# A change to a kernel

A Trainium2 kernel in Tile. Each change is traced through the code before it is run; then its result is given, and at the end why.

## The inputs

From the reference program:

~~~python
D_MODEL = 1024
BATCH = 1
SEQ = 256
DEPTH = 1
N_MIXERS = 4
NORM_EPS = 1e-6
GLA_HEADS = 4
GLA_DK = D_MODEL // 2
GLA_DV = D_MODEL
GLA_RANK = 16
GLA_TAU = 16.0
GLA_CHUNK = 64
GLA_IN = 2 * GLA_DK + 2 * GLA_DV + GLA_RANK
RWKV_HEAD = 64
RWKV_HEADS = D_MODEL // RWKV_HEAD
RWKV_DECAY_RANK = 64
RWKV_A_RANK = 64
RWKV_GATE_RANK = 128
RWKV_GN_EPS = 64e-5
RWKV_SHIFT_MIXES = 6
SB_HEADS = 16
SB_HEAD_DIM = D_MODEL // SB_HEADS
SB_BLOCK = 128
ML_HEADS = 4
ML_DK = D_MODEL // 2
ML_DV = D_MODEL
ML_CHUNK = 64
ML_IN = 2 * ML_DK + 2 * ML_DV + 2 * ML_HEADS
FFN_DIM = 2816
CONV_WIDTH = 3
ATT_HEADS = 8
ATT_HEAD_DIM = 128
KV_LATENT = 256
IDX_HEADS = 8
IDX_DIM = 64
TOPK_MAX = 256
Q_BLOCK = 128
ATT_SCALE = ATT_HEAD_DIM ** -0.5
INDEX_SCALE = (IDX_HEADS ** -0.5) * (IDX_DIM ** -0.5)
DN_HEADS = 8
DN_DK = 128
DN_DV = 128
CONV_WIDTH_2 = 4
CHUNK = 64
N_GROUPS = 4
EXPERTS_PER_GROUP = 8
N_EXPERTS = N_GROUPS * EXPERTS_PER_GROUP
EXPERT_TOPK = 2
EXPERT_FF = 512
MOE_BLOCK = 128
def setup_inputs(seed=0):
    out = dict(first_inputs(seed))
    for name, value in second_inputs(seed + 1).items():
        if name != "x":
            out[name + "_2"] = value
    return out
def setup_inputs(seed=0):
    import zlib
    import numpy as np
    out = dict(_drawn_inputs(seed))
    spreads = {}
    factors = {'l0_gla_out_norm': 2.958,
     'l0_norm2': 2.858,
     'l0_ffn_conv_b': 2.822,
     'b_ada_2': 3.515,
     'kv_norm_g_2': 7.494,
     'dn_norm_g_2': 31.643}
    for name, (base, spread) in spreads.items():
        noise = np.random.default_rng([zlib.crc32(name.encode()), seed]).standard_normal(out[name].shape)
        drawn = base * np.exp(spread * noise) if base else spread * noise
        out[name] = jnp.asarray(drawn.astype(out[name].dtype))
    for name, factor in factors.items():
        out[name] = (out[name] * factor).astype(out[name].dtype)
    return out
~~~

## The kernel

This version passes the check below. Parts that the changes do not touch are left out, as marked.

~~~python
import itertools
from contextlib import ExitStack
import numpy as np
import concourse.bass as bass
import concourse.tile as tile
from concourse import mybir
F32 = mybir.dt.float32
F32R = mybir.dt.float32r
I32 = mybir.dt.int32
AF = mybir.ActivationFunctionType
ALU = mybir.AluOpType
AX = mybir.AxisListType.X
# ... lines 13 to 17 left out
CAP = 64
NRAW, NHI, NLO = 6, 4, 4
# ... lines 20 to 28 left out
    same = (s // 64) == (t // 64)
# ... lines 30 to 44 left out
    for tb in range(2):
# ... lines 46 to 55 left out
    return np.ascontiguousarray(np.concatenate(arrs, axis=1))
# ... lines 57 to 75 left out
def build(tc, I, out, dbg=None):
# ... lines 77 to 79 left out
def _build(ctx, tc, nc, I, out, dbg):
    pe, act, dve, pool = nc.tensor, nc.scalar, nc.vector, nc.gpsimd
    keep = ctx.enter_context(tc.tile_pool(name="keep", bufs=1))
    wp = ctx.enter_context(tc.tile_pool(name="wp", bufs=3))
    resp = ctx.enter_context(tc.tile_pool(name="resp", bufs=2))
    xsp = ctx.enter_context(tc.tile_pool(name="xsp", bufs=1))
    smp = ctx.enter_context(tc.tile_pool(name="smp", bufs=4))
    pm = ctx.enter_context(tc.tile_pool(name="pm", bufs=4, space=PSUM))
    ps = ctx.enter_context(tc.tile_pool(name="ps", bufs=4, space=PSUM))
# ... lines 89 to 92 left out
    def bank(pool_=None, name="bank"):
        p = ps if pool_ is None else pool_
        return p.tile([128, 512], F32, tag="b", name=name)
# ... lines 96 to 98 left out
    rp = rstk.enter_context(tc.tile_pool(name="early", bufs=1, side="right", reuse_waits="tile"))
# ... lines 100 to 119 left out
    def C(n):
        o, s = C_COLS[n]
        return cst[:, o:o + s] if o < N_KEEP else cst2[:, o - N_KEEP:o - N_KEEP + s]
# ... lines 123 to 128 left out
    ident = C("ident")
    def row(n, pl, eng=None, **kw):
        r = pl.tile([128, 1024], F32, name="row_" + n, **kw)
        i = R_NAMES.index(n)
        (eng or pool).dma_start(out=r, in_=I["rows"][i * 1024:(i + 1) * 1024].partition_broadcast(128))
# ... lines 134 to 136 left out
    def wload(src, kn, cn):
        raw = wp.tile([128, kn, cn], F32, tag="raw", name="raw", bufs=NRAW)
# ... lines 139 to 157 left out
        for ct in range(-(-ncols // 256)):
# ... lines 159 to 169 left out
    def linA_(xs, w, K, c0, sink, head=1, tail=1, fine=1):
        xh, xl = xs
        KT = K // 128
        for ct in range(2):
# ... lines 174 to 181 left out
            for i, (k0, kn) in enumerate(tiles):
                held.append((k0, kn) + wload(kslice(w, k0, kn, c0 + ct * 512, 512), kn, 512))
                last = i == len(tiles) - 1
# ... lines 185 to 188 left out
                for tb in range(2):
                    for c in range(n):
                        cs = slice(c * 512 // n, (c + 1) * 512 // n)
# ... lines 192 to 215 left out
    def xtile(slot, dt=F32, name="xt", shape=(8, 256)):
        return xsp.tile([128] + list(shape), dt, tag=f"x{slot}", name=name)
    def split_pair(h, l):
        return xtile(h, F32R, "xh"), xtile(l, F32R, "xl")
    def tsplit_block(src, tb, xs, scale=1.0, kqs=(0, 1)):
# ... lines 221 to 260 left out
    def norm_split(src, g, tmp, tb, xs, r):
        for c in range(2):
            cs = slice(c * 512, (c + 1) * 512)
# ... lines 264 to 271 left out
    for tb in range(2):
# ... lines 273 to 282 left out
    def ada(m, kk):
        raw = wp.tile([128, 1024], F32, tag="raw", name="raw_a", bufs=NRAW)
# ... lines 285 to 288 left out
        with tc.issue_after(lo_last[0]):
            cs = condT[:, kk:kk + 1]
# ... lines 291 to 344 left out
    def spread(src, n, ct, p=None):
# ... lines 346 to 351 left out
    def spread_to(out, src, n):
        for ct in range(2):
            act.activation(out=out[:, ct * 512:(ct + 1) * 512], in_=spread(src, n, ct), func=AF.Copy)
        return out
# ... lines 356 to 359 left out
    with gla:
# ... lines 361 to 390 left out
        for tb in range(2):
# ... lines 392 to 395 left out
        for tb in range(2):
# ... lines 397 to 420 left out
        ki, ke = en, ed
# ... lines 422 to 425 left out
        after = mm_last[0]
        scT = g4([2, 4, 128], "scT")
        ket = g4([2, 4, 128], "ket")
        for tb in range(2):
# ... lines 430 to 444 left out
        after = mm_last[0]
        S = [None] * 4
        og = []
        for tb in range(2):
            og.append(g4([1024], "og"))
            for h in range(4):
# ... lines 451 to 454 left out
                for half in range(2):
                    n = tb * 2 + half
                    rs = slice(half * 64, half * 64 + 64)
                    if n > 0:
                        pe.matmul(o[rs], lhsT=qd[:, h, n * 64:(n + 1) * 64], rhs=S[h], start=False, stop=True,
                                  skip_group_check=True)
# ... lines 461 to 473 left out
        for tb in range(2):
# ... lines 475 to 491 left out
    with tc.tile_pool(reuse_waits="tile", name="ffn", bufs=2) as fp:
# ... lines 493 to 503 left out
        for tb in range(2):
            xn = xn2[tb]
            act.activation(out=xn[:, c0], in_=xn[:, c0], func=AF.Identity, scale=r2[tb])
# ... lines 507 to 510 left out
        with tc.issue_after(pow_last[0]):
# ... lines 512 to 518 left out
        with tc.issue_after(iv):
# ... lines 520 to 523 left out
        def conv(p, c, ch, cw, cb, o):
            wv = V(cw).rearrange("p (j c) -> p j c", j=3)
            act.activation(out=o, in_=p[:, c], func=AF.Identity, scale=wv[:, 2, ch:ch + 1], bias=V(cb)[:, ch:ch + 1])
# ... lines 527 to 530 left out
        for i in range(11):
            gu = {}
            def sink(nm, cw, cb):
                def f(ct, p):
                    o = fp.tile([128, 2, 256], F32, tag=nm, name=nm)
                    for c in range(2):
                        conv(p, c, i * 2 + c, cw, cb, o[:, c])
                    gu[nm] = o
# ... lines 539 to 546 left out
            act.activation(out=hh[:, i * 2:i * 2 + 2], in_=g, func=AF.Copy)
            dve.tensor_tensor(out=hl[:, i * 2:i * 2 + 2], in0=g, in1=hh[:, i * 2:i * 2 + 2].bitcast(F32), op=ALU.subtract)
# ... lines 549 to 561 left out
        with tc.issue_after(lo_last[0]):
# ... lines 563 to 567 left out
        for tb in range(2):
# ... lines 569 to 583 left out
    x2 = xp
    with tc.issue_after(lo_last[0]):
        for tb in range(2):
            dve.scalar_tensor_tensor(out=x2[:, tb], in0=xp[:, tb], scalar=rx[tb], in1=x2r, op0=ALU.mult, op1=ALU.mult)
    tap("x2", x2)
    hst.close()
    adas.close()
    dstk = ExitStack()
    dst = dstk.enter_context(tc.tile_pool(reuse_waits="tile", name="second", bufs=1))
    dnk = ExitStack()
    dnp = dnk.enter_context(tc.tile_pool(reuse_waits="tile", name="dn", bufs=1))
    sbc = ExitStack()
# ... lines 596 to 603 left out
    def sink_g(t):
        def f(ct, tb, p):
            act.activation(out=t[:, tb, ct * 512:(ct + 1) * 512], in_=p, func=AF.Tanh, scale=0.5)
# ... lines 607 to 616 left out
    def sink_sm(ct, p):
        act.activation(out=kidx[0:64], in_=p[0:64, 0], func=AF.Copy)
        act.activation(out=smT[64:96], in_=p[64:96, 0], func=AF.Copy)
# ... lines 620 to 623 left out
    for tb in range(2):
        pe.transpose(p[:, tb * 32:tb * 32 + 32], smT[64:96, tb * 128:(tb + 1) * 128], ident[64:96, 64:96])
# ... lines 626 to 628 left out
    pv = p.rearrange("p (t c) -> p t c", t=2)
    for k0 in range(0, 8, 4):
        hi, lo = wload(kslice(w, k0, 4, 1024, 256), 4, 256)
        for tb in range(2):
            for k in range(4):
                ts = slice(tb * 128, (tb + 1) * 128)
                mm3(pv[:, tb], xsh[0][:, k0 + k, ts], xsh[1][:, k0 + k, ts], hi[:, k], lo[:, k], k0 + k + tb == 0, k0 + k == 7,
                    skip_group_check=True)
    for tb in range(2):
# ... lines 638 to 642 left out
    pv = p.rearrange("p (c t) -> p c t", c=2)
    for c in range(2):
        for tb in range(2):
            pe.transpose(pv[:, c, tb * 128:(tb + 1) * 128], kv[:, tb, c * 128:(c + 1) * 128], ident)
    act.activation(out=kvh, in_=pv, func=AF.Copy)
    dve.tensor_tensor(out=kvl, in0=pv, in1=kvh.bitcast(F32), op=ALU.subtract)
    qidx = q4(name="qidx")
    linB(xsh, w, 1280, 512, lambda ct, p: act.activation(out=qidx[:, ct * 2:ct * 2 + 2], in_=p, func=AF.Copy))
# ... lines 651 to 653 left out
    for tb in range(2):
        Sk = 128 * (tb + 1)
        acc = sb.tile([128, 256], F32, tag="iacc", name="iacc", bufs=2)
        for h in range(8):
            pr = slice((h % 2) * 64, (h % 2) * 64 + 64)
            p = bank()
            pe.matmul(p[:, :Sk], lhsT=qidx[pr, h // 2, tb * 128:(tb + 1) * 128], rhs=kidx[pr, :Sk], start=True, stop=True)
# ... lines 661 to 667 left out
        cau = C(f"cau{tb}")[:, :Sk]
# ... lines 669 to 681 left out
        mb.append(m)
    cqk.append(xtile(0, name="cqk1"))
    cvs = xtile(1, name="cvs")
    def dn_conv(hg, *others):
# ... lines 686 to 688 left out
        for i, (nm, base) in enumerate((("q", 0), ("k", 8), ("v", 16))):
            o = cv[nm]
            def sink(ct, p, i=i, o=o, base=base):
                wv = V("cvw").rearrange("p (j c) -> p j c", j=4)
                for c in range(2):
                    ch = base + hg * 4 + ct * 2 + c
                    oc = o[:, ct * 2 + c]
                    act.activation(out=oc, in_=p[:, c], func=AF.Copy, scale=wv[:, 3, ch:ch + 1])
# ... lines 697 to 705 left out
                for h in range(2):
                    for tb in range(2):
                        pe.transpose(h4(p)[:, h * 2 + tb], o2[:, h, tb * 128:(tb + 1) * 128], ident)
                jv = h4(junk()[:, :512])
                for h in range(2):
                    for tb in range(2):
                        act.activation(out=jv[:, h * 2 + tb], in_=h4(p)[:, h * 2 + tb], func=AF.Square, scale=128.0 ** 0.5 if i == 0 else 1.0,
                                       accum_out=ssq[:, i, tb, ct * 2 + h:ct * 2 + h + 1])
            convs.append(linB_(xsh, w, 1864 + (base + hg * 4) * 128, 512, sink))
# ... lines 715 to 727 left out
    act.activation(out=zb, in_=zb, func=AF.Exp, scale=-1.0)
    act.activation(out=zb, in_=zb, func=AF.Ln, bias=1.0)
    dve.scalar_tensor_tensor(out=gg, in0=za, scalar=0.0, in1=zb, op0=ALU.max, op1=ALU.add)
    ea = sb.tile([128, 8], F32, name="ea")
    with tc.issue_after(ia):
        act.activation(out=ea, in_=SV("alog"), func=AF.Exp)
    dve.scalar_tensor_tensor(out=gg, in0=gg, scalar=-1.0, in1=b8(ea), op0=ALU.mult, op1=ALU.mult)
    be = s16("be")
    act.activation(out=be, in_=bv, func=AF.Exp, scale=-1.0)
# ... lines 737 to 740 left out
    pv = p[:, 0:32].rearrange("p (t c) -> p t c", t=2)
    for tb in range(2):
        pe.matmul(pv[:, tb, 0:8], lhsT=C("u"), rhs=gg[:, tb], start=True, stop=True)
        pe.matmul(pv[:, tb, 8:16], lhsT=C("blk"), rhs=gg[:, tb], start=True, stop=True)
# ... lines 745 to 749 left out
    dve.tensor_tensor(out=eT, in0=GL, in1=G, op=ALU.subtract)
# ... lines 751 to 759 left out
    for n in range(2):
        dve.tensor_tensor(out=wgb[n], in0=wr, in1=gbt[:, n, :, None].to_broadcast([128, 8, 36]), op=ALU.mult)
        dve.tensor_reduce(out=wgs[:, n], in_=wgb[n].rearrange("p k c -> p c k"), op=ALU.add, axis=AX)
    pe.matmul(p[:, 0:72], lhsT=C("ones"), rhs=wgs.rearrange("p n c -> p (n c)"), start=True, stop=True)
    dve.tensor_copy(out=wst, in_=p[:, 0:72].rearrange("p (n c) -> p n c", n=2))
    sbc.close()
    sbc = ExitStack()
    sb = sbc.enter_context(tc.tile_pool(reuse_waits="tile", name="dnb", bufs=1))
    def dtile(shape, name, bufs=1):
        return sb.tile([128] + list(shape), F32, tag=name, name=name, bufs=bufs)
    def turned(src):
        p = bank()
        for h in range(4):
            pe.transpose(h4(p)[:, h], src[:, h:h + 1].to_broadcast([128, 128]), ident)
        return p
    def dn_prep_a(hg, cv, ssq):
# ... lines 776 to 793 left out
        for tb in range(2):
# ... lines 795 to 798 left out
            dve.tensor_tensor(out=dt, in0=h4(pg), in1=bc4(G[:, tb, hs]), op=ALU.subtract)
            dve.tensor_tensor(out=dt, in0=dt, in1=C("neg")[:, None, :].to_broadcast([128, 4, 128]), op=ALU.add)
# ... lines 801 to 826 left out
        dve.tensor_copy(out=W, in_=C("i16").rearrange("p (a b) -> p a b", a=16)[0:64])
        for i in range(1, 16):
            dve.tensor_tensor(out=tmp[:, 0:i, 0:i], in0=nB[:, 0:i, i:i + 1].to_broadcast([64, i, i]), in1=W[:, 0:i, 0:i], op=ALU.mult)
            dve.tensor_reduce(out=W[:, i, 0:i], in_=tmp[:, 0:i, 0:i].rearrange("p j c -> p c j"), op=ALU.add, axis=AX)
# ... lines 831 to 834 left out
    def dn_prep_b(hg, d, others, n):
# ... lines 836 to 842 left out
        for tb in range(2):
            ts = slice(tb * 128, (tb + 1) * 128)
            p = bank()
            for h in range(4):
                pe.transpose(h4(p)[:, h], ck[:, h, ts], ident)
# ... lines 848 to 850 left out
            for h in range(4):
                pe.transpose(h4(p)[:, h], cvv[:, h, ts], ident)
# ... lines 853 to 856 left out
        for tb in range(2):
            p = bank()
            for h in range(4):
                with tc.issue_after(mm_last[0]):
                    pe.transpose(h4(p)[:, h], Tm[:, tb, h], ident)
            act.activation(out=TT[:, tb], in_=h4(p), func=AF.Copy)
        for l in (4, 5):
# ... lines 864 to 868 left out
            for tb in range(2):
                am = dtile((4, 128), "am", 2)
                pool.tensor_tensor(out=am, in0=AT[:, tb], in1=C(f"m{l}")[:, None, :].to_broadcast([128, 4, 128]), op=ALU.mult)
                X = dtile((4, 128), "X", 2)
# ... lines 873 to 876 left out
                act.activation(out=hv(X, 0), in_=pb_(px), func=AF.Copy)
                Xs.append(X)
            for tb in range(2):
                X = Xs[tb]
# ... lines 881 to 883 left out
                if l < 5:
# ... lines 885 to 887 left out
                    dve.tensor_tensor(out=hv(Tm[:, tb], 0), in0=hv(Tm[:, tb], 0), in1=pb_(pt), op=ALU.subtract)
                dve.tensor_tensor(out=hv(TT[:, tb], 1), in0=hv(TT[:, tb], 1), in1=pb_(py), op=ALU.subtract)
        for tb in range(2):
# ... lines 891 to 893 left out
            act.activation(out=nwT[:, tb], in_=h4(p), func=AF.Copy, scale=-1.0)
        d.update(ktl=ktl, vb=vb, TT=TT, nwT=nwT)
    def dn_chunks(hg, d):
# ... lines 897 to 899 left out
        for n in range(4):
            tb, half = n // 2, n % 2
            rs = slice(half * 64, half * 64 + 64)
            if half == 0:
                vn = dtile((4, 128), "vn", 2)
                pov, pvv = h4(bank()), h4(bank())
                for h in range(4):
                    pe.matmul(pvv[:, h], lhsT=TT[:, tb, h], rhs=vb[:, tb, h], start=h == 0, stop=False, skip_group_check=True)
            if n > 0:
                for h in range(4):
                    pe.matmul(pvv[rs, h], lhsT=nwT[:, tb, h, rs], rhs=St[:, h], start=False, stop=True, skip_group_check=True)
            act.activation(out=vn[rs], in_=pvv[rs], func=AF.Copy)
# ... lines 912 to 921 left out
            def inter(start):
                for h in range(4):
                    pe.matmul(pov[rs, h], lhsT=qd[:, h, n * 64:(n + 1) * 64], rhs=St[:, h], start=start and h == 0, stop=False, skip_group_check=True)
            if tb == 1:
                inter(True)
            if half == 1:
                for h in range(4):
                    pe.matmul(pov[:, h], lhsT=qkT[:, tb, h], rhs=vn[:, h], start=tb == 0 and h == 0, stop=tb == 1, skip_group_check=True)
# ... lines 930 to 933 left out
            if half == 1:
# ... lines 935 to 939 left out
                dve.tensor_reduce(out=ms, in_=jv, op=ALU.add, axis=AX)
# ... lines 941 to 953 left out
    def sink_qa(ct, p):
        act.activation(out=qa[:, ct * 2:ct * 2 + 2], in_=p, func=AF.Copy)
    kth, vat = [], []
    def kv_():
        wuk, wuv = (I[n][0].rearrange("h (k p) d -> p (h k) d", p=128) for n in ("w_uk_2", "w_uv_2"))
        for hp in range(4):
            if hp % 2 == 0:
                hi, lo = wload(wuk[:, hp * 4:hp * 4 + 8], 8, 128)
                kth.append(dst.tile([128, 4, 256], F32, tag="qkT", name="kth", bufs=2))
# ... lines 963 to 969 left out
            act.activation(out=kth[hp // 2][:, (hp % 2) * 2:(hp % 2) * 2 + 2], in_=pv, func=AF.Copy)
            yield
        vt = xtile(2, name="vat", shape=(2, 1024))
        vat.extend([vt[:, 0], vt[:, 1]])
        for ct in range(2):
# ... lines 975 to 977 left out
            for tb in range(2):
# ... lines 979 to 983 left out
                act.activation(out=vat[tb][:, ct * 512:(ct + 1) * 512], in_=p, func=AF.Copy)
# ... lines 985 to 994 left out
    for tb in range(2):
# ... lines 996 to 1004 left out
    sbc = ExitStack()
# ... lines 1006 to 1008 left out
    for pr in range(NE // 2):
        for nm in ("w_gate_2", "w_up_2"):
            for j in range(2):
                for e in range(2):
                    plist.append((pr, nm, e, j, I[nm][0, 2 * pr + e, j * 512:(j + 1) * 512, :].rearrange("(p k) n -> p (k n)", k=4)))
        if pr:
            for j in range(2):
                for e in range(2):
                    plist.append((pr - 1, "w_down_2", e, j, I["w_down_2"][0, 2 * pr - 2 + e, j * 256:(j + 1) * 256, :].rearrange("(p k) n -> p (k n)", k=2)))
        if pr == NE // 2 - 1:
            for c in range(2):
                for e in range(2):
                    plist.append((pr, "w_down_2", e, 2 + c, I["w_down_2"][0, 2 * pr + e, :, c * 512:(c + 1) * 512].rearrange("(j p k) n -> p j k n", j=2, k=2)))
        ahead.append(len(plist))
    plist.insert(FIRST, plist.pop(EP))
    plist.insert(FIRST, plist.pop(EP))
    ahead[0] = max(ahead[0], FIRST + 1)
    lohi = [(wp, t, NLO) for i in range(NLO) for t in ("lo", "hi")]
# ... lines 1027 to 1033 stand in the diff
        if i in (FIRST - 1, FIRST):
            cyc.append((("pf", "early", 3), ("pf", "early", 3) if i == FIRST else half.pop(0)[1]))
            if i < FIRST:
                half.append((i, cyc[-1][1]))
            continue
        big.sort(key=lambda t: t[0])
        if big[0][0] <= half[1][0]:
            cyc.append(big.pop(0)[1])
            big.append((i, cyc[-1]))
        else:
            cyc.append((half.pop(0)[1], half.pop(0)[1]))
            half += [(i, t) for t in cyc[-1]]
    wt = {}
    cnt = [0]
    piece_last = [None]
    def load(d, s):
        with tc.issue_after(piece_last[0]) if piece_last[0] else ExitStack():
            piece_last[0] = nc.sync.dma_start(out=d, in_=s).ins
    def wpiece(n=1):
        for _ in range(n):
            if cnt[0] == len(plist):
                return
            pr, nm, e, j, src = plist[cnt[0]]
            slot = cyc[cnt[0]]
            cnt[0] += 1
            ks = 2 if nm == "w_down_2" and j < 2 else 4
            if len(slot) == 2:
                parts = []
                for pl, tg, bf in slot:
                    pl = mp if pl == "pf" else pl
                    parts.append(pl.tile([128, 1024], F32, tag=tg, name="wmoe", bufs=bf))
            else:
                pl, tg, bf = slot
                pl = mp if pl == "pf" else pl
                t = pl.tile([128, 2048], F32, tag=tg, name="wmoe", bufs=bf)
                parts = [t[:, 0:1024], t[:, 1024:2048]] if nm == "w_down_2" and j >= 2 else [t]
            n = ks // len(parts)
            for i, t in enumerate(parts):
                tv = t.rearrange("p (k n) -> p k n", k=n)
                if nm == "w_down_2" and j >= 2:
# ... lines 1074 to 1076 left out
                for k in range(n):
                    if nm == "w_down_2" and j >= 2:
                        wt[pr, nm, e, i * n + k, j - 2] = tv[:, k]
                    else:
                        wt[pr, nm, e, j * ks + i * n + k] = tv[:, k]
    yatt = xtile(1, F32R, "yatth"), sb.tile([128, 8, 256], F32R, name="yattl")
    def att_p(tb, hp):
# ... lines 1084 to 1087 left out
        pv = p[:, :2 * Sk].rearrange("p (h t) -> p h t", h=2)
# ... lines 1089 to 1094 left out
        dve.tensor_reduce(out=mx, in_=s, op=ALU.max, axis=AX)
        dve.tensor_scalar(out=mx, in0=mx, scalar1=-1.0, scalar2=None, op0=ALU.mult)
        sums = smp.tile([128, 2], F32, tag="sums", name="sums")
        for h in range(2):
            act.activation(out=s[:, h], in_=s[:, h], func=AF.Exp, bias=mx[:, h:h + 1], accum_out=sums[:, h:h + 1])
# ... lines 1100 to 1103 left out
    def att_y(tb, hp, s):
# ... lines 1105 to 1107 left out
        pv = p[:, :2 * Sk].rearrange("p (k h t) -> p k h t", h=2, k=tb + 1)
        for kc in range(tb + 1):
            for h in range(2):
                pe.transpose(pv[:, kc, h], s[:, h, kc * 128:(kc + 1) * 128], ident)
        pT = q4((128, 2, 2, 128), name="pT", bufs=2)
        act.activation(out=pT[:, :tb + 1], in_=pv, func=AF.Copy)
        p = bank()
        pv = p[:, :256].rearrange("p (h t) -> p h t", h=2)
# ... lines 1116 to 1120 left out
        act.activation(out=oh, in_=pv, func=AF.Copy)
        dve.tensor_tensor(out=ol, in0=pv, in1=oh.bitcast(F32), op=ALU.subtract)
    steps = [(tb, hp) for tb in range(2) for hp in range(4)]
    pend = []
    for st in steps:
        pend.append(st + (att_p(*st),))
# ... lines 1127 to 1132 left out
    for _ in linA_(ydn, I["w_br_dn_2"][0], 1024, 0, sink_b(g1_, False)):
        if cnt[0] < NPE:
            wpiece()
    for i, _ in enumerate(linA_(yatt, I["w_br_att_2"][0], 1024, 0, sink_b(mg, True))):
        if i in BA:
            with tc.issue_after(raw_last[0]):
# ... lines 1139 to 1141 left out
    ctx2 = ctx.enter_context(ExitStack())
    mp = ctx2.enter_context(tc.tile_pool(reuse_waits="tile", name="moe", bufs=2))
    xsm = split_pair(1, 2)
    for tb in range(2):
        tsplit_block(mg[:, tb], tb, xsm, scale=0.5)
    gt1 = spread_to(mp.tile([128, 1024], F32, name="gt1", tag="xg", bufs=1), rowsT, 0)
    gbi = mp.tile([128, 2, 2, 4], F32, name="gbi", bufs=1)
    for n in range(2):
        pool.dma_start(out=gbi[:, n], in_=rowscr[5 + n].rearrange("(q p k) -> p q k", q=2, k=4))
    def mt(shape, name):
        return mp.tile([128] + list(shape), F32, name=name, bufs=1)
    lst = [smp.tile([128, 4, 6], F32, tag="bnst", name="bnst") for _ in range(2)]
    v3 = resp.tile([128, 2, 1024], F32, tag="res", name="v3")
    v3T = mp.tile([128, 8, 256], F32, tag="pf", name="v3T", bufs=NPF)
    plg = [bank() for _ in range(2)]
    late = []
    def sink_o(c, tb, p):
# ... lines 1159 to 1161 left out
        for old in list(late):
            with tc.issue_after(mm_last[0]):
                if next(old, 0) == 0:
                    late.remove(old)
        dve.tensor_tensor(out=v3[:, tb, s], in0=p, in1=gt1[:, s], op=ALU.mult)
        dve.tensor_tensor(out=v3[:, tb, s], in0=x2[:, tb, s], in1=v3[:, tb, s], op=ALU.add)
        for q in range(c, c + n, 256):
            dve.bn_stats(out=lst[tb][:, q // 256], in_=v3[:, tb, q:q + 256])
        def more():
            p = bank()
            pv = p.rearrange("p (k t) -> p k t", k=4)
            for i, k in enumerate(ks):
                pe.transpose(pv[:, i], v3[:, tb, k * 128:(k + 1) * 128], ident)
            act.activation(out=v3T[:, ks[0]:ks[-1] + 1, tb * 128:(tb + 1) * 128], in_=pv[:, 0:len(ks)], func=AF.Copy)
            yield 1
            for k in ks:
                pe.matmul(plg[tb][:, 0:36], lhsT=v3T[:, k, tb * 128:(tb + 1) * 128], rhs=wgb[0][:, k], start=k == 0, stop=k == 7)
        late.append(more())
    linA(xsm, I["w_out_2"][0], 1024, 0, sink_o, tail=TAIL, fine=FINE)
    for old in late[::-1]:
        next(old, 0)
    for old in late:
        for _ in old:
            pass
    wpiece(N1 - cnt[0])
    def lstat(st):
        mvv = smp.tile([128, 2], F32, tag="bnmv", name="bnmv")
        dve.bn_aggr(out=mvv, in_=st)
        return mvv[:, 0:1], rsqrt(mvv[:, 1:2], 1e-5, 1)
# ... lines 1191 to 1203 stand in the diff
        nm = smp.tile([128, 1], F32, tag="nm", name="nm")
# ... lines 1205 to 1215 stand in the diff
        dve.tensor_reduce(out=kx[:, tb:tb + 1], in_=kg, op=ALU.max, axis=AX)
        dve.tensor_scalar(out=kg, in0=kg, scalar1=kx[:, tb:tb + 1], scalar2=-BIG, op0=ALU.is_lt, op1=ALU.mult)
        dve.tensor_tensor(out=e.rearrange("p (g e) -> p g e", g=4), in0=l[:, 4:36].rearrange("p (g e) -> p g e", g=4),
                          in1=kg[:, :, None].to_broadcast([128, 4, 8]), op=ALU.add)
        dve.max(out=m8[:, tb], in_=e)
        dve.scalar_tensor_tensor(out=ke[:, tb], in0=e, scalar=m8[:, tb, 1:2], in1=C("io32"), op0=ALU.is_ge, op1=ALU.mult)
# ... lines 1222 to 1229 stand in the diff
        i = pe.matmul(p[:, 0:32], lhsT=C("lall"), rhs=sel[:, tb], start=tb == 0, stop=True)
        dve.scalar_tensor_tensor(out=pos[:, tb], in0=sel[:, tb], scalar=-1000.0, in1=p[:, 0:32], op0=ALU.mult, op1=ALU.add)
        return i.ins
    def onehots(g, tb):
        return dve.tensor_tensor(out=dms[g][:, tb], in0=pos[:, tb, 4 * g:4 * g + 4, None].to_broadcast([128, 4, 64]),
                                 in1=C("io64")[:, None, :].to_broadcast([128, 4, 64]), op=ALU.is_equal).ins
    chain = [None]
    def inorder(f, *a, **k):
        with tc.issue_after(chain[0]) if chain[0] else ExitStack():
            i = f(*a, **k).ins
        if started:
# ... lines 1241 to 1250 stand in the diff
        return mp.tile([128, 2, 4, 64], F32R, tag="dm", name="dm", bufs=1)
    dms = {0: dtile_()}
    picked = [bank(pm) for _ in range(4)]
    route(0)
    onehots(0, 0)
    for ff in range(4):
        pick(pk(picked, ff), 0, ff, 0)
    with tc.issue_after(route(1)):
        for ff in range(4, 8):
            pick(pk(picked, ff), 0, ff, 0)
    idm = onehots(0, 1)
    for ff in range(8):
        pick(pk(picked, ff), 0, ff, 1)
    Gm = mt([2, 32], "Gm")
    Gp = mp.tile([128, 2, 16, 4], F32R, name="Gp", bufs=1)
    def gates():
        eg = mt([2, 4], "eg")
        m1, m2 = m8[:, :, 0], m8[:, :, 1]
        dve.tensor_tensor(out=eg, in0=lg[:, :, 0:4], in1=bt(mg_, 4), op=ALU.subtract)
        act.activation(out=eg, in_=eg, func=AF.Exp)
        gp_ = mt([2], "gp")
        dve.tensor_reduce(out=gp_, in_=eg, op=ALU.add, axis=AX)
        p2 = mt([2], "p2")
        dve.tensor_tensor(out=p2, in0=m2, in1=m1, op=ALU.subtract)
        act.activation(out=p2, in_=p2, func=AF.Exp)
        ee = el
        dve.tensor_tensor(out=ee, in0=el, in1=bt(m1, 32), op=ALU.subtract)
        act.activation(out=ee, in_=ee, func=AF.Exp)
        dve.tensor_tensor(out=ee, in0=ee, in1=sel, op=ALU.mult)
        g1 = mt([2], "g1")
        dve.scalar_tensor_tensor(out=g1, in0=p2, scalar=1.0, in1=gp_, op0=ALU.add, op1=ALU.mult)
        dve.reciprocal(out=g1, in_=g1)
        dve.tensor_tensor(out=Gm, in0=ee, in1=bt(g1, 32), op=ALU.mult)
        for tb in range(2):
            v = Gm[:, tb].rearrange("p (r e) -> p r e", e=2)
            dve.tensor_copy(out=Gp[:, tb, :, 0:2], in_=v)
            dve.tensor_tensor(out=Gp[:, tb, :, 2:4], in0=v, in1=Gp[:, tb, :, 0:2].bitcast(F32), op=ALU.subtract)
        tap("Gm", Gm)
    def gather(g):
        if g:
# ... lines 1291 to 1297 stand in the diff
                p = bank()
                pf_ = [p[:, 0:256], p[:, 256:512]]
                for i in range(2):
                    for tb in range(2):
                        pick(pf_[i], g, ff + i, tb)
            pv = pk(picked, ff) if g == 0 else pf_[ff % 2]
            g_, b_ = (gbi[:, n, ff // 4, ff % 4:ff % 4 + 1] for n in range(2))
            if ff % 2:
# ... lines 1306 to 1314 stand in the diff
        for q in range(2):
            for tb in range(2):
                d = dm[:, tb, 2 * q:2 * q + 2].bitcast(F32).rearrange("p e c -> p (e c)")
                inorder(pe.transpose, pv[:, q, tb], d, ident)
        for q in range(2):
# ... lines 1320 to 1344 stand in the diff
        def wdyn(src):
            t = mp.tile([128, 512], F32, tag="dm", name="wdyn", bufs=1)
            pool.dma_start(out=t, in_=src)
            return t
        o = early("ov")
        started.clear()
        chain[0] = None
        a, hk, hT = o[:, 0:512], o[:, 512:640], h4(o[:, 512:1024])
        nover = nc.values_load(novi[0:1, 0:1], min_val=0, max_val=1024)
        with tc.If(nover > 0):
            with tc.For_i(0, NE, 1) as e:
                for tb in range(2):
                    for nm in ("w_gate_2", "w_up_2"):
                        gu = bank()
# ... lines 1359 to 1366 stand in the diff
                            act.activation(out=a, in_=gu, func=AF.Silu)
                        else:
                            dve.tensor_tensor(out=a, in0=a, in1=gu, op=ALU.mult)
                    p = bank()
                    pv = p.rearrange("p (k t) -> p k t", k=4)
                    for k in range(4):
                        pe.transpose(pv[:, k], a[:, k * 128:(k + 1) * 128], ident)
                    act.activation(out=hT, in_=pv, func=AF.Copy)
                    py = [bank() for _ in range(2)]
                    for kk in range(4):
                        for ct, cs in enumerate(halves):
                            t = wdyn(I["w_down_2"][0, bass.ds(e, 1), kk * 128:(kk + 1) * 128, cs].rearrange("o p n -> p (o n)"))
                            pe.matmul(py[ct], lhsT=hT[:, kk], rhs=t, start=kk == 0, stop=kk == 3)
                    for ct, cs in enumerate(halves):
                        dve.scalar_tensor_tensor(out=a, in0=py[ct], scalar=gov[:, tb, bass.ds(e, 1)], in1=gt2[:, cs], op0=ALU.mult, op1=ALU.mult)
                        pe.matmul(yps[tb][ct], lhsT=ident, rhs=a, start=False, stop=False, skip_group_check=True)
# ... lines 1383 to 1385 left out
    def early(name):
        return mp.tile([128, 1024], F32, tag="early", name=name, bufs=3)
    def four():
        return early("few").rearrange("p (a n) -> p a n", a=4)
    def gate_up(pr, xg):
        gps = {}
        off = pr % 2 * 128
        for nm in ("w_gate_2", "w_up_2"):
            p = bank()
            for k in range(8):
                for e in range(2):
                    inorder(pe.matmul, p[e * 64:e * 64 + 64], lhsT=xg[:, k, off + e * 64:off + e * 64 + 64], rhs=wt[pr, nm, e, k], start=k == 0, stop=k == 7)
            gps[nm] = p
            if nm == "w_gate_2":
                while late_:
                    late_.pop(0)()
        if pr == 0:
            hst_.append(early("hsT").rearrange("p (a n) -> p a n", a=2))
        hs_ = hst_[0][:, 0]
        act.activation(out=hs_, in_=gps["w_gate_2"], func=AF.Silu)
        dve.tensor_tensor(out=hs_, in0=hs_, in1=gps["w_up_2"], op=ALU.mult)
        return hs_
    def turn(hs_, last=False):
        p = bank()
        pv = p.rearrange("p (k t) -> p k t", k=4)
        for k in range(4):
            inorder(pe.transpose, pv[:, k], hs_[:, k // 2 * 256 + k % 2:k // 2 * 256 + 256:2], ident)
        hT = mp.tile([128, 4, 128], F32, tag="xg", name="hT", bufs=1) if last else h4(hst_[0][:, 1])
        act.activation(out=hT, in_=pv, func=AF.Copy)
        return hT
# ... lines 1416 to 1435 stand in the diff
    def stats(c):
        for tb in range(2):
            dve.bn_stats(out=fst[tb][:, c], in_=yps[tb][c])
    def ending():
        for c in range(2):
            stats(c)
        mrs = [lstat(fst[tb]) for tb in range(2)]
        nm1 = smp.tile([128, 1], F32, tag="nm", name="nm1")
        dve.scalar_tensor_tensor(out=nm1, in0=mrs[1][0], scalar=-1.0, in1=mrs[1][1], op0=ALU.mult, op1=ALU.mult)
        for c, cs in enumerate(halves):
            act.activation(out=fin[:, 1, cs], in_=yps[1][c], func=AF.Identity, scale=mrs[1][1], bias=nm1)
        for tb, c in ((1, 0), (0, 0), (0, 1), (1, 1)):
            v, cs = fin[:, tb, halves[c]], halves[c]
            if tb == 0:
                dve.scalar_tensor_tensor(out=v, in0=yps[tb][c], scalar=mrs[tb][0], in1=lgb[0][:, cs], op0=ALU.subtract, op1=ALU.mult)
                dve.scalar_tensor_tensor(out=v, in0=v, scalar=mrs[tb][1], in1=lgb[1][:, cs], op0=ALU.mult, op1=ALU.add)
            else:
                eng = (pool, dve)[c]
                eng.tensor_tensor(out=v, in0=v, in1=lgb[0][:, cs], op=ALU.mult)
                eng.tensor_tensor(out=v, in0=v, in1=lgb[1][:, cs], op=ALU.add)
            nc.sync.dma_start(out=out[0, tb * 128:(tb + 1) * 128, cs], in_=v)
    def spare(shape, dt, name):
        return pre.tile([128] + shape, dt, tag="pe", name=name, bufs=NPE)
    def down_end(pr, hT, cT, gs, pl, hTl, cTl, gsl):
        q = pr % 2
        yp = [bank() for _ in range(2)]
        for k in range(4):
            for e in range(2):
# ... lines 1464 to 1475 stand in the diff
        for c, yl in enumerate(yls):
            for k in range(4):
                for e in range(2):
                    es = slice(e * 64, e * 64 + 64)
                    inorder(pe.matmul, yl[es], lhsT=hTl[:, k, es], rhs=wt[pl, "w_down_2", e, k, c], start=k == 0, stop=k == 3)
# ... lines 1481 to 1495 stand in the diff
        last = pr == NP - 1
        while cnt[0] < ahead[pr]:
# ... lines 1498 to 1506 stand in the diff
                for tb in range(2):
                    spread(rowsT, 5, ct, yps[tb][ct])
            gt2 = spread_to(early("gt2"), rowsT, 1)
        if pr == RES:
            for ct in range(2):
                pa = spread(rowsT, 4, ct)
                few = four()
# ... lines 1514 to 1520 stand in the diff
            fin = spare([2, 1024], F32, "fin")
            ending()
            overflow()
            break
# ... lines 1525 to 1531 stand in the diff
RA, RB = 5, 2
TA, TB = 1, 2
BA, AHD = (0, 2), 3
TAIL, ZH, FP_, ZP_, NB0, NB1, FINE = 1, 2, 3, 3, 11, 15, 2
def pack(inputs):
    g = lambda n: np.asarray(inputs[n])
    def fm(a, n):
        return a.reshape(-1, n, 128).transpose(2, 0, 1).reshape(128, -1)
    cw = g("l0_ffn_conv_w")
    cb = g("l0_ffn_conv_b")[None]
    vec = np.concatenate([fm(cw[:, :FF], 22), fm(cw[:, FF:], 22), fm(cb[:, :FF], 22), fm(cb[:, FF:], 22),
                          fm(g("conv_w_2")[0], 24), fm(g("c_2"), 8), fm(g("b_ada_2"), 48), fm(g("final_norm"), 8),
                          fm(g("ln_g_2")[0, 0], 8), fm(g("ln_b_2")[0, 0], 8)], axis=1)
    rows = np.concatenate([g("l0_norm1"), g("l0_gla_out_norm"), g("l0_norm2"), g("ln_g_2")[0, 1], g("ln_b_2")[0, 1]])
    svec = np.concatenate([g("kv_norm_g_2")[0], g("dn_norm_g_2")[0], g("a_log_2")[0], g("dt_bias_2")[0]])
    wup = np.concatenate([g("l0_gla_w_alpha_up"), g("l0_gla_b_alpha")[None]], axis=0)
# ... lines 1548 to 1553 left out
    wr = np.concatenate([g("w_route_grp_2")[0], g("w_route_exp_2")[0]], axis=1)
# ... lines 1555 to 1564 left out
    arrays, I = {}, {}
    for n, a in pack(inputs).items():
        arrays[f"in_{n}_dram"] = a
        I[n] = nc.dram_tensor(f"in_{n}_dram", a.shape, mybir.dt.from_np(a.dtype), kind="ExternalInput").ap()
# ... lines 1569 to 1573 left out
~~~

## The check

Each version is built for the chip and then run in the instruction-level simulator with its race detector on. The run must end, and the outputs must be finite and agree with the reference within bounds. A version can fail by a data race, a semaphore race, a deadlock, NaN or inf, wrong values, a read of memory that it has not written, or a refusal by the build. The simulator fills memory that was never written with NaN and refuses most reads of bytes that still belong to an earlier tile. Tile gives a tile its slot at its first write; tiles of one tag take their slots in the order in which the code first writes them, while other ready work may be reordered; a deadlock over slots is found when the kernel is built. The race detector takes semaphore waits and drains, with what follows from them, as order. Queue order serves between TensorE's matmuls and transposes, except in the row-tile case below; on another engine it does not order a compute instruction's write after an earlier compute instruction's read, whatever the distance. It also counts as data races, when nothing orders them, two engines on one PSUM bank and 32-partition quadrant, reads included; two matmuls from different row tiles of one tiling mode into one bank and quadrant; and two Pool instructions in which different Q7 cores both read or both write the same 16 partitions, the cores being counted from each operand's start partition. A wait on an engine's compute instruction covers its earlier compute instructions. Most reads of SBUF or PSUM bytes last written under another tensor's name are refused, padding included.

## Change 1, to the kernel above

~~~diff
--- before.py
+++ after.py
@@ -1027,7 +1027,7 @@
     ring = [("pf", "half", 1)] + [(wp, "raw", NRAW)] * RA + lohi[:RB] + [(wp, "raw", NRAW)] * (NRAW - RA) + lohi[RB:]
     pf, pe_, res_ = ("pf", "pf", NPF), (pre, "pe", NPE), (resp, "res", 2)
     x_ = [(xsp, f"x{i}", 1) for i in (0, 3)]
-    big = [(k - 100, t) for k, t in enumerate([pe_] * NPE + [x_[1], x_[0]] + [pf] * (NPF - 1))] + [(k - 50, t) for k, t in enumerate([pf, res_])] + [(52, res_)]
+    big = [(k - 100, t) for k, t in enumerate([pe_] * NPE + [x_[1], x_[0]] + [pf] * (NPF - 1))] + [(k - 50, t) for k, t in enumerate([(xsp, "x2", 1), res_, pf, res_])]
     half = [(k - 80, t) for k, t in enumerate(ring)]
     cyc = []
     for i in range(len(plist)):
@@ -1191,13 +1191,12 @@
     halves = [slice(0, 512), slice(512, 1024)]
     lg = mt([2, 36], "lg")
     mrs = []
-    n3 = v3
     bt = lambda ap, n: ap[:, :, None].to_broadcast([128, 2, n])
     mg_, kg_, kx = mt([2], "mg_"), mt([2, 4], "kg_"), mt([2], "kx")
     el, m8, ke, k8 = mt([2, 32], "el"), mt([2, 8], "m8"), mt([2, 32], "ke"), mt([2, 8], "k8")
     sel, pos = mt([2, 32], "sel"), mt([2, 32], "pos")
     sel_last = [None]
-    n3h, n3l = (xtile(i, F32R, nm, (2, 2, 4, 128)) for i, nm in ((1, "n3h"), (2, "n3l")))
+    n3 = xtile(1, F32, "n3", (2, 2, 4, 128))
     pkq = lambda ap: ap.rearrange("p (c k) -> p k c", k=4)
     def route(tb):
         m, r = lstat(lst[tb])
@@ -1205,11 +1204,9 @@
         dve.scalar_tensor_tensor(out=nm, in0=m, scalar=-1.0, in1=r, op0=ALU.mult, op1=ALU.mult)
         l = lg[:, tb]
         dve.scalar_tensor_tensor(out=l, in0=wst[:, 0], scalar=nm, in1=wst[:, 1], op0=ALU.mult, op1=ALU.add)
-        with ExitStack():
-            dve.scalar_tensor_tensor(out=l, in0=plg[tb][:, 0:36], scalar=r, in1=l, op0=ALU.mult, op1=ALU.add)
+        dve.scalar_tensor_tensor(out=l, in0=plg[tb][:, 0:36], scalar=r, in1=l, op0=ALU.mult, op1=ALU.add)
         for q, cs in enumerate(halves):
-            act.activation(out=n3[:, tb, cs], in_=v3[:, tb, cs], func=AF.Identity, scale=r, bias=nm)
-            act.activation(out=n3h[:, tb, q], in_=pkq(n3[:, tb, cs]), func=AF.Copy)
+            act.activation(out=n3[:, tb, q], in_=pkq(v3[:, tb, cs]), func=AF.Identity, scale=r, bias=nm)
         kg, e = kg_[:, tb], el[:, tb]
         dve.tensor_reduce(out=mg_[:, tb:tb + 1], in_=l[:, 0:4], op=ALU.max, axis=AX)
         dve.scalar_tensor_tensor(out=kg, in0=l[:, 0:4], scalar=mg_[:, tb:tb + 1], in1=C("io4"), op0=ALU.is_ge, op1=ALU.mult)
@@ -1222,8 +1219,6 @@
         dve.scalar_tensor_tensor(out=ke[:, tb], in0=e, scalar=m8[:, tb, 1:2], in1=ke[:, tb], op0=ALU.is_gt, op1=ALU.add)
         dve.max(out=k8[:, tb], in_=ke[:, tb])
         sel_last[0] = dve.tensor_scalar(out=sel[:, tb], in0=ke[:, tb], scalar1=k8[:, tb, 1:2], scalar2=None, op0=ALU.is_ge).ins
-        for q, cs in enumerate(halves):
-            dve.tensor_tensor(out=n3l[:, tb, q], in0=pkq(n3[:, tb, cs]), in1=n3h[:, tb, q].bitcast(F32), op=ALU.subtract)
         p = bank()
         if tb:
             pe.matmul(p[:, 0:32], lhsT=C("ones"), rhs=sel[:, 0], start=True, stop=False)
@@ -1241,10 +1236,8 @@
             chain[0] = i
     started = []
     def pick(pv, g, ff, tb):
-        q, k = ff // 4, ff % 4
-        for i, n in enumerate((n3h, n3l)):
-            inorder(pe.matmul, pv, lhsT=n[:, tb, q, k], rhs=dms[g][:, tb].rearrange("p e c -> p (e c)"),
-                    start=tb == 0 and i == 0 and ff % 2 == 0, stop=tb == 1 and i == 1, skip_group_check=True)
+        inorder(pe.matmul, pv, lhsT=n3[:, tb, ff // 4, ff % 4], rhs=dms[g][:, tb].bitcast(F32).rearrange("p e c -> p (e c)"),
+                start=tb == 0 and ff % 2 == 0, stop=tb == 1, skip_group_check=True)
     def pk(p, ff):
         return p[ff // 2][:, ff % 2 * 256:ff % 2 * 256 + 256]
     def dtile_():
@@ -1291,7 +1284,6 @@
             dms[g] = dtile_()
             for tb in range(2):
                 onehots(g, tb)
-        dm = dms[g]
         xg = mp.tile([128, 8, 256], F32, tag="xg", name="xg", bufs=1)
         for ff in range(8):
             if g and ff % 2 == 0:
@@ -1306,9 +1298,9 @@
                 dve.tensor_scalar(out=xg[:, ff], in0=pv, scalar1=g_, scalar2=b_, op0=ALU.mult, op1=ALU.add)
             else:
                 act.activation(out=xg[:, ff], in_=pv, func=AF.Identity, scale=g_, bias=b_)
-        if g == 0:
-            with tc.issue_after(idm):
-                gates()
+        return xg
+    def givers(g):
+        dm = dms[g]
         p, pg = bank(), bank()
         pv = p.rearrange("p (q t c) -> p q t c", q=2, t=2)
         pgv = pg[:, 0:8].rearrange("p (q h e) -> p q e h", q=2, h=2)
@@ -1320,25 +1312,16 @@
             for tb in range(2):
                 d = dm[:, tb, 2 * q:2 * q + 2].rearrange("p e c -> p (e c)")
                 inorder(pe.matmul, pg[:, 4 * q:4 * q + 4], lhsT=d, rhs=Gp[:, tb, 2 * g + q], start=tb == 0 and q == 0, stop=tb == 1, skip_group_check=True)
-        cT = mp.tile([128, 2, 2, 128], F32R, tag="cT", name="cT", bufs=2)
+        cT = mp.tile([128, 2, 2, 128], F32, tag="cT", name="cT", bufs=2)
         act.activation(out=cT, in_=pv, func=AF.Copy)
         gs = mp.tile([128, 2], F32, tag="gs", name="gs", bufs=2)
         for e in range(2):
             es = slice(e * 64, e * 64 + 64)
             dve.tensor_reduce(out=gs[es], in_=pgv[es, :, e], op=ALU.add, axis=AX)
-        return xg, cT, gs
+        return cT, gs
     NP = NE // 2
-    xg, cT, gs = gather(0)
-    gov = ke
-    dve.tensor_scalar(out=gov, in0=pos, scalar1=CAP - 1000.0, scalar2=None, op0=ALU.is_ge)
-    dve.tensor_tensor(out=gov, in0=gov, in1=sel, op=ALU.mult)
-    nov = mt([1], "nov")
-    dve.tensor_reduce(out=nov, in_=gov.rearrange("p t e -> p (t e)"), op=ALU.add, axis=AX)
-    p = bank()
-    pe.matmul(p[0:1, 0:2], lhsT=nov, rhs=C("ones")[:, 0:2], start=True, stop=True)
-    novi = mp.tile([1, 1], I32, name="novi", bufs=1)
-    dve.tensor_copy(out=novi, in_=p[0:1, 0:1])
-    dve.tensor_tensor(out=gov, in0=gov, in1=Gm, op=ALU.mult)
+    xg = gather(0)
+    gates()
     normT = mp.tile([16, 128], F32, name="normT", bufs=1)
     pool.dma_start(out=normT, in_=I["rows"][3072:5120].rearrange("(q c) -> q c", q=16))
     def overflow():
@@ -1359,8 +1342,7 @@
                         for f in range(8):
                             t = wdyn(I[nm][0, bass.ds(e, 1), f // 4 * 512:f // 4 * 512 + 512, :].rearrange("o (p k) n -> p (o k) n", k=4)[:, f % 4])
                             p = bank()
-                            for i, n in enumerate((n3h, n3l)):
-                                pe.matmul(p[:, 0:128], lhsT=n[:, tb, f // 4, f % 4].bitcast(F32), rhs=ident, start=i == 0, stop=i == 1)
+                            pe.transpose(p[:, 0:128], n3[:, tb, f // 4, f % 4], ident)
                             act.activation(out=hk, in_=p[:, 0:128], func=AF.Identity, scale=gbi[:, 0, f // 4, f % 4:f % 4 + 1], bias=gbi[:, 1, f // 4, f % 4:f % 4 + 1])
                             pe.matmul(gu, lhsT=hk, rhs=t, start=f == 0, stop=f == 7)
                         if nm == "w_gate_2":
@@ -1416,20 +1398,17 @@
     late_ = []
     def down(pr, hT, cT, gs):
         q = pr % 2
+        y = early("y").rearrange("p (a n) -> p a n", a=2)
         for c, cs in enumerate(halves):
             yp = bank()
             for k in range(4):
                 for e in range(2):
                     es = slice(e * 64, e * 64 + 64)
                     inorder(pe.matmul, yp[es], lhsT=hT[:, k, es], rhs=wt[pr, "w_down_2", e, k][:, cs], start=k == 0, stop=k == 3)
-            dve.scalar_tensor_tensor(out=yp, in0=yp, scalar=gs[:, q:q + 1], in1=gt2[:, cs], op0=ALU.mult, op1=ALU.mult)
-            y2 = mp.tile([128, 2, 512], F32R, tag="early", name="y2", bufs=3)
-            act.activation(out=y2[:, 0], in_=yp, func=AF.Copy)
-            dve.tensor_tensor(out=y2[:, 1], in0=yp, in1=y2[:, 0].bitcast(F32), op=ALU.subtract)
-            def combine(c=c, y2=y2):
+            dve.scalar_tensor_tensor(out=y[:, c], in0=yp, scalar=gs[:, q:q + 1], in1=gt2[:, cs], op0=ALU.mult, op1=ALU.mult)
+            def combine(c=c):
                 for tb in range(2):
-                    for i in range(2):
-                        inorder(pe.matmul, yps[tb][c], lhsT=cT[:, q, tb], rhs=y2[:, i], start=False, stop=False, skip_group_check=True)
+                    inorder(pe.matmul, yps[tb][c], lhsT=cT[:, q, tb], rhs=y[:, c], start=False, stop=False, skip_group_check=True)
             late_.append(combine)
             if c == 1:
                 late_.pop(0)()
@@ -1464,12 +1443,9 @@
                 es = slice(e * 64, e * 64 + 64)
                 for c, cs in enumerate(halves):
                     inorder(pe.matmul, yp[c][es], lhsT=hT[:, k, es], rhs=wt[pr, "w_down_2", e, k][:, cs], start=k == 0, stop=k == 3)
-        ys = []
+        y = spare([2, 512], F32, "y")
         for c, cs in enumerate(halves):
-            dve.scalar_tensor_tensor(out=yp[c], in0=yp[c], scalar=gs[:, q:q + 1], in1=gt2[:, cs], op0=ALU.mult, op1=ALU.mult)
-            ys.append(spare([2, 512], F32R, "y2e"))
-            act.activation(out=ys[c][:, 0], in_=yp[c], func=AF.Copy)
-            dve.tensor_tensor(out=ys[c][:, 1], in0=yp[c], in1=ys[c][:, 0].bitcast(F32), op=ALU.subtract)
+            dve.scalar_tensor_tensor(out=y[:, c], in0=yp[c], scalar=gs[:, q:q + 1], in1=gt2[:, cs], op0=ALU.mult, op1=ALU.mult)
         few = spare([4, 256], F32, "few")
         ql = pl % 2
         yls = [bank() for _ in range(2)]
@@ -1481,15 +1457,14 @@
                 if c == 0 and k == 1:
                     for cc in range(2):
                         for tb in range(2):
-                            for i in range(2):
-                                inorder(pe.matmul, yps[tb][cc], lhsT=cT[:, q, tb], rhs=ys[cc][:, i], start=False, stop=False, skip_group_check=True)
+                            inorder(pe.matmul, yps[tb][cc], lhsT=cT[:, q, tb], rhs=y[:, cc], start=False, stop=False, skip_group_check=True)
             for d in range(2):
                 s = slice(d * 256, d * 256 + 256)
                 dve.scalar_tensor_tensor(out=few[:, 2 * c + d], in0=yl[:, s], scalar=gsl[:, ql:ql + 1], in1=gt2[:, c * 512 + d * 256:c * 512 + d * 256 + 256], op0=ALU.mult, op1=ALU.mult)
         for c in range(2):
             for tb in range(2):
                 for d in range(2):
-                    inorder(pe.matmul, yps[tb][c][:, d * 256:d * 256 + 256], lhsT=cTl[:, ql, tb].bitcast(F32), rhs=few[:, 2 * c + d], start=False, stop=True, skip_group_check=True)
+                    inorder(pe.matmul, yps[tb][c][:, d * 256:d * 256 + 256], lhsT=cTl[:, ql, tb], rhs=few[:, 2 * c + d], start=False, stop=True, skip_group_check=True)
     todo = None
     started.append(1)
     for pr in range(NP):
@@ -1498,9 +1473,23 @@
             wpiece()
         if last:
             lgb = [spread_to(wp.tile([128, 1024], F32, tag="raw", name="lgb", bufs=NRAW), normT, n) for n in range(2)]
-        hs_, back = gate_up(pr, xg), (cT, gs)
+        hs_ = gate_up(pr, xg)
+        if pr == 0:
+            cT, gs = givers(0)
+            gov = ke
+            dve.tensor_scalar(out=gov, in0=pos, scalar1=CAP - 1000.0, scalar2=None, op0=ALU.is_ge)
+            dve.tensor_tensor(out=gov, in0=gov, in1=sel, op=ALU.mult)
+            nov = mt([1], "nov")
+            dve.tensor_reduce(out=nov, in_=gov.rearrange("p t e -> p (t e)"), op=ALU.add, axis=AX)
+            p = bank()
+            inorder(pe.matmul, p[0:1, 0:2], lhsT=nov, rhs=C("ones")[:, 0:2], start=True, stop=True)
+            novi = mp.tile([1, 1], I32, name="novi", bufs=1)
+            dve.tensor_copy(out=novi, in_=p[0:1, 0:1])
+            dve.tensor_tensor(out=gov, in0=gov, in1=Gm, op=ALU.mult)
+        back = cT, gs
         if pr % 2 and not last:
-            xg, cT, gs = gather(pr // 2 + 1)
+            xg = gather(pr // 2 + 1)
+            cT, gs = givers(pr // 2 + 1)
         if pr == 1:
             yps = [[bank(pm) for _ in range(2)] for _ in range(2)]
             for ct in range(2):
@@ -1514,7 +1503,8 @@
                 for tb in range(2):
                     for q in range(0, 512, 256):
                         ax = few[:, tb * 2 + q // 256]
-                        dve.tensor_tensor(out=ax, in0=n3[:, tb, ct * 512 + q:ct * 512 + q + 256], in1=pa[:, q:q + 256], op=ALU.mult)
+                        dve.tensor_tensor(out=ax.rearrange("p (c k) -> p c k", k=4), in0=n3[:, tb, ct, :, q // 4:q // 4 + 64].rearrange("p k c -> p c k"),
+                                          in1=pa[:, q:q + 256].rearrange("p (c k) -> p c k", k=4), op=ALU.mult)
                         inorder(pe.matmul, yps[tb][ct][:, q:q + 256], lhsT=ident, rhs=ax, start=False, stop=False, skip_group_check=True)
         if last:
             down_end(*todo, pr, turn(hs_, True), *back)
@@ -1525,7 +1515,7 @@
         if todo is not None:
             down(*todo)
         todo = pr, turn(hs_), *back
-NPE, NPF, N1 = 6, 3, 19
+NPE, NPF, N1 = 6, 3, 20
 GR, GR2 = 0, 3
 RES = 4
 FIRST, EP = 11, 2
~~~

### Trace

1. Hunks in order.
- `big`: the tail `[pf, res_]` plus a late `(52, res_)` becomes `[x2, res_, pf, res_]`. This changes which slot each weight piece takes.
- `route`: `n3` is now one F32 tile in slot x1, and x2 no longer holds `n3l`. `v3` is not written in place.
- `pick`: one F32 matmul instead of two F32R ones.
- `gather` is split, and `givers` holds the turn of `dm`, `cT` (now F32) and `gs`. `gates()` moves after `gather(0)`, and the overflow count after `gate_up(0)`.
- `overflow`: one transpose replaces two identity matmuls.
- `down` and `down_end`: `y` is one F32 tile (tag "early", or "pe" through `spare`).
- Main loop: `givers` calls, and the `RES` read of `n3` is permuted.
- `N1` goes from 19 to 20.

2. Does `n3` fit and hold what is read? `xtile(1, F32, "n3", (2, 2, 4, 128))` is 2048 floats, the size of (8, 256). `route` writes `n3[:, tb, q]` from `pkq(v3[:, tb, cs])`, so column c*4+k of a half lands at [k, c]. `pick` takes `n3[:, tb, ff // 4, ff % 4]`, a [128,128] block. The `RES` line takes c from q//4 to q//4+63 for all k, which is columns q to q+255 in (c k) order, matching `pa[:, q:q + 256]`. This closes.

3. Are the PSUM flags of `pick` right? Bank ff//2 holds two 256-column groups. `start=tb == 0 and ff % 2 == 0` clears the bank once. The odd group then finds clear bits and overwrites, and tb=1 adds. The Trainium skill (PSUM page) gives this idiom for disjoint columns. For g=0 all tb=0 picks precede the tb=1 picks. For g>0 the order is i=0 tb 0, 1 and then i=1 tb 0, 1 with no further start. Both are right.

4. Do "early" slots suffice (3)? Pieces 10 and 11 take three. `hsT` takes one after the gate matmuls of pair 0, `gt2` another at pr 1, and `y` the third. The c=1 `combine` waits in `late_` until the next `gate_up`, which pops it after the gate matmuls. `few` at pr 4 is written after that, and the next `y` after `few` is consumed. No cycle arises here.

5. Piece slots now. `ring` has 1+5+2+1+6 = 15 halves: index 0 half, 1-5 raw, 6 lo, 7 hi, 8 raw, 9-14 lo/hi alternating. By hand:
- i=0..9: six pe, x3, x0, pf, pf. i=10, 11: early pieces, with half re-queued at key 10.
- i=12..18: seven pairs, indices 1-14, since -50 is above every ring key.
- i=19..22: x2, res, pf, res (`big[0][0]` = -50 against `half[1][0]` = 12).
- i=23..32: pe x6, x3, x0, pf, pf (keys 0..9).
- i=33..39: `big[0][0]` is 19 and `half[1][0]` runs 12 to 18, so seven pairs starting at index 0.
- i=40..53: fourteen big (keys 19..32 against 33). i=54..60: seven pairs.

The period is 21, and each pair round uses 14 of the 15 halves, so its start index falls by one: 33→0, 54→14, 75→13, 96→12, 117→11, 138→10, 159→9, 180→8.

6. The first new slot: piece 19 in x2 follows `xsm[1]`, whose last reader is `linA(xsm, ...)`, before `wpiece(N1 - cnt[0])`. Piece 20 in res needs `x2`'s or `v3`'s slot. Both end by `route(1)`, and the load is issued at pr 2. These close.

7. The last trip. `plist` has 8 pieces for pair 0, then 12 per pair, and 4 extra at the end: `ahead[14]` = 176 and `ahead[15]` = 192 with 32 experts. Pieces 176-183 are gate/up of pair 15, 184-187 down of pair 14, 188-191 down of pair 15. The round at 180 starts at index 8:
- 180: raw(8), lo. 181, 182: hi/lo. 183: hi, half.
- 184: raw1, raw2. 185: raw3, raw4. 186: raw5, lo.

So all six "raw" slots (`NRAW` = 6) hold pieces read only in the last trip: one an up piece of pair 15, five down pieces of pair 14.

8. Who else wants "raw" there? After `while cnt[0] < ahead[pr]` has issued all pieces comes `lgb = [spread_to(wp.tile([128, 1024], F32, tag="raw", name="lgb", bufs=NRAW), normT, n) for n in range(2)]`, before `hs_ = gate_up(pr, xg)`. Tiles of a tag are first written in code order, so `lgb[0]` is the seventh raw tile. It waits for a release of one of the six: earliest raw(8), after the up matmuls of `gate_up(15)`. `lgb[1]` must wait for `down_end`'s matmuls on pieces 184-186.

9. Could `gate_up(15)` run ahead? `spread_to` makes one `spread(src, n, ct)` result per half, four in all, each copied by `act.activation(out=out[...])` into `lgb`. The body of `spread` is left out, but the calls here pass no `p`, so it must find a bank itself: `bank()` is `ps`, tag "b", 4 slots. The four spreads fill them in code order. `gate_up`'s `p = bank()` is the fifth and needs a spread bank released. That release needs the copy into `lgb`, which needs a raw slot, which needs `gate_up`'s matmuls. The cycle closes. Were the banks from `pm`, `yps` holds all four from pr 1 to the end, so no escape lies there.

10. Does the old code show the same? The old tail gives a period of 20: 169, 170, 172-176 are pairs starting at index 8, 177 pf, 178 res, 179-184 pe, 185-188 big, 189-190 pairs starting at index 7, 191 res. Pieces 174 and 175 hold raw1-raw4 and are down pieces of pair 13, consumed in trip 14. `lgb` therefore finds free raw slots. The constant is not the fault; the shift of the cycle is.

11. Remaining places, briefly. `transpose(p[:, 0:128], n3...)` is F32 in and out. `spare` makes three tiles instead of four, and piece 191 takes a pe slot from 170, an up piece of pair 14, already consumed. `gates` writes `Gp` before `givers(0)` reads it. `gov = ke` is formed after `ke`'s last use in `route`. Nothing more is found.

12. Weighing. The slot cycle in the last trip does not depend on the schedule: six raw tiles wait on `gate_up(15)` and `down_end`, while `lgb` in front of them holds the banks. A deadlock over slots is found at build time, before any value is computed. The only unseen part is `spread`'s body, and its four results have to sit in some bank. The forecast is a deadlock.

Verdict before the run: it deadlocks (chance of passing: 6 in 100).

### Result

The version deadlocked.

~~~text
DeadlockException: Deadlock detected!
Tile bank_9350 (needed by I-9351, InstMatmult from kernel.py::1234) is waiting for a slot of tag 'b' of pool 'ps' (bufs=4); all of that tag's slots are held by bank_9325, bank_9331, bank_9338, bank_9344.
Tile lgb_9324 (needed by I-9330, InstActivation from kernel.py::354) is waiting for a slot of tag 'raw' of pool 'wp' (bufs=6); all of that tag's slots are held by wmoe_9282, wmoe_9298, wmoe_9299, wmoe_9302, wmoe_9303, wmoe_9306.
If the tiles on a line above must be live at the same time, raise bufs= for their tag or give some of them another tag.
  line 1560, in kernel: with tile.TileContext(nc) as tc:
~~~

## Trying a fix

Steps 7 to 9 found this. `lgb_9324` wants a `raw` slot; its six holders are the `wmoe` pieces 180 and 184-186. `bank_9350` is the gate bank behind the four spread banks (9325 to 9344). `lgb` needs slots whose readers precede the last trip.

~~~diff
--- before.py
+++ after.py
@@ -1473,5 +1473,5 @@
             wpiece()
         if last:
-            lgb = [spread_to(wp.tile([128, 1024], F32, tag="raw", name="lgb", bufs=NRAW), normT, n) for n in range(2)]
+            lgb = [spread_to(spare([1024], F32, "lgb"), normT, n) for n in range(2)]
         hs_ = gate_up(pr, xg)
         if pr == 0:
~~~

Pieces 170-175 hold the six `pe` slots and are read by the end of trip 14. In the last trip piece 191, two `lgb`, `y`, `few` and `fin` make exactly six, so none waits on a later reader, and the spread banks drain. The single `y` tile leaves that room. The count has no margin, and the deadlock may have hidden a race or a wrong value; both risks look moderate. Chance of passing: 84 in 100.

The patched version passed the check.

The patched version passed, so the slot cycle is gone and nothing that it hid fails the check; it was not run on a chip. The patch cures the fault and keeps the whole change. It gives up the two `pe` slots left over in the last trip. That `bank_9350` is the gate bank follows from the message, though `spread`'s body is left out. Line 1234 is the call in `inorder`, through which `gate_up` issues its matmuls, and the numbers after `lgb_9324` leave room for just the four spreads, the copies and the second `lgb` before it. That the count is exactly six rests on `NE` being 32.

## Why change 1 failed

The rule comes from the message and the check: tiles of one tag get slots in code order, and a slot cycle stops the build. Before the change the period of 20 protected the `lgb` line: pieces 174 and 175 put down pieces of pair 13 into four raw slots, and those are read in trip 14, ahead of `lgb`.

On a chip. The build stops while the instructions are being ordered, so no program exists and nothing reaches a chip.

The trace in hindsight. The forecast was right, and by the real cause. Steps 7 to 9 decided it. Recounting gives the same figures: 15 ring halves, period 21, pair rounds at 33, 54, up to 180 at index 8, and `ahead` of 176 and 192. Step 10's period of 20, with 169 starting at index 8, also holds.

Step 12 is false in "The only unseen part is `spread`'s body": the value of `NE`, 32 in step 7, is not printed either, nor that `x2` sits in a res slot (step 6). Step 7 is false in "five down pieces of pair 14": five raw slots hold tiles of three down pieces, 184 to 186, and the pair has only four. The count of six raw slots is right.

The message settles both doubts that bear on the failure: all of `ps` was held by four banks numbered just before the waiting one, as the four spreads would be, and the six raw holders agree with 32 experts. The patched version's pass bears out step 11 as well: the remaining places raised no fault.

To carry over. When a change alters the list from which a cyclic slot order is built, recompute the order up to the last pieces and see which pieces hold a shared tag where another tile of that tag is written. If that tile is filled from PSUM banks, check whether the releasing matmuls need those same banks.
